# A change to a kernel

A Trainium2 kernel in raw Bass. Each change is traced through the code before it is run; then its result is given, and at the end why.

## The inputs

From the reference program:

~~~python
D_MODEL = 1024
BATCH = 1
SEQ = 256
DEPTH = 2
CHUNK = 64
Q_BLOCK = 128
EPS = 1e-6
N_MOD = 6
MLA_HEADS = 8
MLA_NOPE = 64
MLA_ROPE = 32
MLA_V = 64
Q_LORA = 256
KV_LORA = 128
ROPE_BASE = 10000.0
SB_HEADS = 8
SB_HEAD_DIM = 64
MLA_WIDTH = MLA_HEADS * MLA_V
SB_WIDTH = SB_HEADS * SB_HEAD_DIM
MIX_WIDTH = MLA_WIDTH + SB_WIDTH
IN_COLS = Q_LORA + KV_LORA + MLA_ROPE + 3 * SB_WIDTH
SPLIT_POINTS = (Q_LORA, Q_LORA + KV_LORA, Q_LORA + KV_LORA + MLA_ROPE,
                Q_LORA + KV_LORA + MLA_ROPE + SB_WIDTH,
                Q_LORA + KV_LORA + MLA_ROPE + 2 * SB_WIDTH)
D_FF = 2560
N_EXPERTS = 8
TOP_K = 2
D_FF_EXPERT = 3584
N_DENSE = (DEPTH + 1) // 2
N_MOE = DEPTH // 2
kernel_name = 'hymba_mla_stickbreaking_moe_adaln_chunk_causal'
_drawn_inputs = setup_inputs
def setup_inputs(seed: int = 0) -> dict:
    key = jax.random.key(seed)
    ks = jax.random.split(key, 24)
    f32 = jnp.float32
    def nrm(k, shape, scale):
        return jax.random.normal(k, shape, f32) * scale
    def gain(k, shape):
        return 1.0 + 0.1 * jax.random.normal(k, shape, f32)
    offset = jax.random.randint(ks[2], (BATCH, 1), 0, 64) * CHUNK
    positions = (offset + jnp.arange(SEQ, dtype=jnp.int32)[None, :]).astype(jnp.int32)
    return {
        'x': nrm(ks[0], (BATCH, SEQ, D_MODEL), 1.0),
        'c': nrm(ks[1], (BATCH, D_MODEL), 1.0),
        'positions': positions,
        'w_ada': nrm(ks[3], (DEPTH, D_MODEL, N_MOD * D_MODEL), 0.5 * D_MODEL ** -0.5),
        'b_ada': nrm(ks[4], (DEPTH, N_MOD * D_MODEL), 0.02),
        'g_mix': gain(ks[5], (DEPTH, D_MODEL)),
        'g_ffn': gain(ks[6], (DEPTH, D_MODEL)),
        'w_in': nrm(ks[7], (DEPTH, D_MODEL, IN_COLS), D_MODEL ** -0.5),
        'g_q_lat': gain(ks[8], (DEPTH, Q_LORA)),
        'w_uq': nrm(ks[9], (DEPTH, Q_LORA, MLA_HEADS * (MLA_NOPE + MLA_ROPE)), Q_LORA ** -0.5),
        'g_kv_lat': gain(ks[10], (DEPTH, KV_LORA)),
        'w_ukv': nrm(ks[11], (DEPTH, KV_LORA, MLA_HEADS * (MLA_NOPE + MLA_V)), KV_LORA ** -0.5),
        'g_grp_mla': gain(ks[12], (DEPTH, MLA_WIDTH)),
        'g_grp_sb': gain(ks[13], (DEPTH, SB_WIDTH)),
        'w_out': nrm(ks[14], (DEPTH, MIX_WIDTH, D_MODEL), MIX_WIDTH ** -0.5),
        'w_ff_gate': nrm(ks[15], (N_DENSE, D_MODEL, D_FF), D_MODEL ** -0.5),
        'w_ff_up': nrm(ks[16], (N_DENSE, D_MODEL, D_FF), D_MODEL ** -0.5),
        'w_ff_down': nrm(ks[17], (N_DENSE, D_FF, D_MODEL), D_FF ** -0.5),
        'w_router': nrm(ks[18], (N_MOE, D_MODEL, N_EXPERTS), D_MODEL ** -0.5),
        'b_router': nrm(ks[19], (N_MOE, N_EXPERTS), 0.01),
        'w_ex_gate': nrm(ks[20], (N_MOE, N_EXPERTS, D_MODEL, D_FF_EXPERT), D_MODEL ** -0.5),
        'w_ex_up': nrm(ks[21], (N_MOE, N_EXPERTS, D_MODEL, D_FF_EXPERT), D_MODEL ** -0.5),
        'w_ex_down': nrm(ks[22], (N_MOE, N_EXPERTS, D_FF_EXPERT, D_MODEL), D_FF_EXPERT ** -0.5),
        'g_final': gain(ks[23], (D_MODEL,)),
    }
def setup_inputs(seed=0):
    import zlib
    import numpy as np
    out = dict(_drawn_inputs(seed))
    spreads = {}
    factors = {'g_q_lat': 3.918, 'b_router': 7.861}
    for name, (base, spread) in spreads.items():
        noise = np.random.default_rng([zlib.crc32(name.encode()), seed]).standard_normal(out[name].shape)
        drawn = base * np.exp(spread * noise) if base else spread * noise
        out[name] = __import__('jax').numpy.asarray(drawn.astype(out[name].dtype))
    for name, factor in factors.items():
        out[name] = (out[name] * factor).astype(out[name].dtype)
    return out
~~~

## The kernel

This version passes the check below. Parts that the changes do not touch are left out, as marked.

~~~python
# ... lines 1 to 3 stand in the diff
import concourse.bass as bass
from concourse import mybir
ALU = mybir.AluOpType
ACT = mybir.ActivationFunctionType
AX = mybir.AxisListType
F32 = mybir.dt.float32
F32R = mybir.dt.float32r
I32 = mybir.dt.int32
U32 = mybir.dt.uint32
P = 128
EPS = 1e-6
CHUNK = 64
MASKED = -1e30
ROPE_BASE = 10000.0
# ... lines 18 to 23 stand in the diff
ROUND = 12582912.0
PI_IN = 3.1415925
def trunk_kernel(nc, x_in, c_in, positions, w_ada, b_ada, g_mix, g_ffn, w_in, g_q_lat, w_uq, g_kv_lat,
                 w_ukv, g_grp_mla, g_grp_sb, w_out, w_ff_gate, w_ff_up, w_ff_down, w_router, b_router,
                 w_ex_gate, w_ex_up, w_ex_down, g_final, out):
    L, D, _ = w_ada.shape
    T = x_in.shape[1]
    G = T // P
    KD = D // P
# ... lines 33 to 40 left out
    FF = w_ff_gate.shape[2]
    E, FE = w_ex_gate.shape[1], w_ex_gate.shape[3]
    FC, EC = FF // 512, FE // 512
# ... lines 44 to 53 left out
        for half in range(2):
# ... lines 55 to 72 left out
    order = ffn_order(EC)
    ff_order = ffn_order(FC)
    chunks = [(0, c) for c in range(12)] + [(1, c) for c in (0, 1, 2, 3, 6, 7, 8, 9, 4, 5, 10, 11)]
    IN_FF = range(10, 20)
# ... lines 77 to 82 left out
    for l in range(L):
# ... lines 84 to 92 left out
        for half in range(2):
# ... lines 94 to 114 left out
        if l == 0:
            n_ff = len(stream)
            done = 2 * IN_FF.start
# ... lines 118 to 124 left out
    N0 = len(stream)
# ... lines 126 to 130 left out
    units_of = {use: [n for n, s in enumerate(stream) if s[3] == use] for use in counts}
    S0 = counts["split"]
    NU = len(order)
    at = {u: j for j, u in enumerate(order)}
# ... lines 135 to 140 stand in the diff
        def sem(name):
            return ctx.enter_context(nc.semaphore(name))
        bank = [ctx.enter_context(nc.psum_tensor(f"bank{i}", [P, 512], F32)) for i in range(8)]
        raw = sb("raw", [P, RAW, UNIT])
        w_hi = sb("w_hi", [P, SPLIT, UNIT], F32R)
        w_lo = sb("w_lo", [P, SPLIT, UNIT], F32R)
# ... lines 147 to 155 left out
        h_lo = sb("h_lo", [P, KD, T], F32R)
        ident = sb("ident", [P, P])
        ones = sb("ones", [P, P])
        from_here = sb("from_here", [P, P])
# ... lines 160 to 165 stand in the diff
        mod = sb("mod", [P, L, 2, 2, KD])
        modt = sb("modt", [P, 2, KD])
        squares = sb("squares", [P, 4])
# ... lines 169 to 171 left out
        ring_sum = sb("ring_sum", [P, 2, 512])
# ... lines 173 to 206 left out
        norm_only.close()
        ff_sum = sb("ff_sum", [P, len(IN_FF), 512], where=ffn)
        ffn.close()
        moe = ExitStack()
# ... lines 211 to 219 stand in the diff
        acc = sb("acc", [P, G, D], where=moe)
        sel = sb("sel", [P, G, P], where=moe)
        sel_t = sb("sel_t", [P, T], F32R, where=moe)
        logits = sb("logits", [P, G, E], where=moe)
        logits_t = e_act[0:E, 0:T]
        top = sb("top", [P, G, 8], where=moe)
        topi = sb("topi", [P, G, 8], U32, where=moe)
        topf = sb("topf", [P, G, 8], where=moe)
        hot = sb("hot", [P, G, 2, E], where=moe)
# ... lines 229 to 235 stand in the diff
        full_i = sb("full_i", [P, 1], I32, where=moe)
        moe.close()
        pre = ExitStack()
        rows1 = sb("rows1", [P, P], where=pre)
# ... lines 240 to 248 left out
        unit_in = [sem(f"unit_in{i}") for i in range(RAW)]
        small_in = sem("small_in"); pos_in = sem("pos_in"); x_in_s = sem("x_in_s")
        bias_in = sem("bias_in"); router_in = sem("router_in"); final_in = sem("final_in")
        hi_done = sem("hi_done"); lo_done = sem("lo_done")
        split_used = sem("split_used"); plain_used = sem("plain_used")
# ... lines 254 to 260 left out
        cs_ready = sem("cs_ready"); w_done = sem("w_done"); stick_done = sem("stick_done"); pv_done = sem("pv_done")
        osb_done = sem("osb_done")
        latn_done = sem("latn_done"); lat_tp = sem("lat_tp"); latt_done = sem("latt_done")
        kv_act = sem("kv_act"); qtok_done = sem("qtok_done"); vmla_done = sem("vmla_done"); qkrot_done = sem("qkrot_done")
        qk_tp = sem("qk_tp"); qt_act = sem("qt_act"); qt_dve = sem("qt_dve")
        s_ready = sem("s_ready"); max_done = sem("max_done"); p_done = sem("p_done"); p_tp = sem("p_tp")
        pt_done = sem("pt_done"); mpv_done = sem("mpv_done"); omla_done = sem("omla_done")
        quarter_done = sem("quarter_done"); x_done = sem("x_done")
# ... lines 269 to 275 stand in the diff
        e_tp = sem("e_tp"); ehi_done = sem("ehi_done"); elo_done = sem("elo_done")
        ye_done = sem("ye_done"); yl_done = sem("yl_done"); sc_ready = sem("sc_ready"); acc_done = sem("acc_done")
        acc_zero = sem("acc_zero"); ye_end = sem("ye_end"); yl_end = sem("yl_end"); sc_end = sem("sc_end")
        acc_end = sem("acc_end"); fin_acc = sem("fin_acc"); fin_x = sem("fin_x"); fin_y = sem("fin_y")
        out_done = sem("out_done")
        act_own = sem("act_own"); dve_own = sem("dve_own"); pool_own = sem("pool_own")
        ONE_LAYER = 3
        block = ctx.enter_context(nc.Block())
        def unit_view(n):
            _, k, cols, _ = stream[n]
# ... lines 286 to 289 left out
        def _(sp):
# ... lines 291 to 311 left out
            for n in range(2, N0):
                if n == 10:
                    for part, t in ((2, gate_m), (5, gate_f)):
                        sp.dma_start(t[:, :], bias(0, part)).then_inc(bias_in, 16)
                if n == n_ff + 8:
                    sp.wait_ge(x_done, 4)
                    sp.dma_start(gate_m[:, :], bias(1, 2)).then_inc(bias_in, 16)
                if n == n_second + RAW + 1:
# ... lines 320 to 329 stand in the diff
                        dst = raw[:, slot, :].rearrange("p (k n) -> p k n", k=2)
                    else:
                        w = w_ex_gate if kind == "gate" else w_ex_up
                        src = w[0, bass.ds(e, 1), half * 512:(half + 1) * 512, c * 512:(c + 1) * 512].rearrange(
                            "o (k p) n -> p (o k) n", p=P)
                        dst = raw[:, slot, :].rearrange("p (k n) -> p k n", k=4)
                    sp.dma_start(dst, src).then_inc(unit_in[slot], 16)
            sp.dma_start(final_gain[:, :], g_final.rearrange("(o d) -> o d", o=1).to_broadcast([P, D])).then_inc(final_in, 16)
            sp.dma_start(wr[:, :, :], w_router[0].rearrange("(k p) e -> p k e", p=P)).then_inc(router_in, 16)
            sp.dma_start(br[:, :], b_router[0:1, :].to_broadcast([P, E])).then_inc(router_in, 16)
# ... lines 340 to 352 stand in the diff
            sp.wait_ge(out_done, 16 * G)
        @block.gpsimd
        def _(pool):
            n = 0
            for t in (ident, from_here, before, chunked, strict, ones, slot_no):
                if t is slot_no:
                    pool.iota(t[:, :], pattern=[[1, P]], base=0, channel_multiplier=0,
                              allow_small_or_imprecise_dtypes=True).then_inc(pool_own, 1)
# ... lines 361 to 367 left out
            pool.wait_ge(pool_own, n)
            pool.affine_select(out=ident[:, :], in_=ident[:, :], compare_op=ALU.not_equal, fill=1.0, base=0,
                               pattern=[[-1, P]], channel_multiplier=1).then_inc(consts, 1)
            pool.affine_select(out=from_here[:, :], in_=from_here[:, :], compare_op=ALU.is_ge, fill=0.0, base=0,
                               pattern=[[-1, P]], channel_multiplier=1).then_inc(consts, 1)
            pool.affine_select(out=before[:, :], in_=before[:, :], compare_op=ALU.is_gt, fill=0.0, base=0,
                               pattern=[[1, P]], channel_multiplier=-1).then_inc(consts, 1)
# ... lines 375 to 380 stand in the diff
        def _(act_e):
            own = [0]
            def link(ins):
                ins.then_inc(act_own, 1)
                own[0] += 1
                act_e.wait_ge(act_own, own[0])
            def hi(s):
                n = units_of["split"][s]
                words = stream[n][1] * stream[n][2]
# ... lines 390 to 409 left out
            for l in range(L):
# ... lines 411 to 531 left out
                if l == 0:
                    for j, (kind, c, half) in enumerate(ff_order):
                        if j >= FF_FIRST:
                            hi(s); s += 1
                        if (kind, half) == ("up", 1):
                            act_e.wait_ge(split_used, ends["gate", c])
                            if c > 0:
                                act_e.wait_ge(a_done, 2 * c)
                            for i in range(2):
                                act_e.activation(act[:, 2 * i:2 * i + 2, :], bank[i][:, :].rearrange("p (k t) -> p k t", t=T),
                                                 ACT.Silu).then_inc(silu_done, 1)
            act_e.wait_ge(rd_done, 1)
            act_e.activation(tw[:, :, 1], tw[:, :, 0], ACT.Exp).then_inc(re_done, 1)
# ... lines 545 to 594 stand in the diff
            act_e.preload_act_table_set(EXP_LN)
            for g in range(G):
                act_e.wait_ge(fin_x, 2 * g + 2)
# ... lines 598 to 600 left out
        def _(dve):
            own = [0]
            def link(ins):
                ins.then_inc(dve_own, 1)
                own[0] += 1
                dve.wait_ge(dve_own, own[0])
            def lo(s):
                n = units_of["split"][s]
                words = stream[n][1] * stream[n][2]
# ... lines 610 to 920 left out
            for g in range(G):
                ins = dve.max_index(topi[:, g, :], top[:, g, :], logits[:, g, :])
# ... lines 923 to 927 left out
            for g in range(G):
                for i in range(2):
                    ins = dve.tensor_scalar(hot[:, g, i, :], slot_no[:, 0:E], topf[:, g, i:i + 1], None, ALU.is_equal)
# ... lines 931 to 933 left out
            dve.tensor_tensor(chosen[:, :, :], hot[:, :, 0, :], hot[:, :, 1, :], ALU.add).then_inc(ch_done, 1)
# ... lines 935 to 937 left out
            link(dve.tensor_tensor(tw[:, :, 3], tw[:, :, 1], tw[:, :, 2], ALU.mult))
            for g in range(G):
                link(dve.tensor_scalar(comb[:, g, :], hot[:, g, 0, :], tw[:, g, 2:3], None, ALU.mult))
                link(dve.scalar_tensor_tensor(out=comb[:, g, :], in0=hot[:, g, 1, :], scalar=tw[:, g, 3:4],
# ... lines 942 to 955 stand in the diff
            def add_rows(i, done):
                g, half = i // 2, i % 2
# ... lines 958 to 1031 stand in the diff
            gb = gate_f[:, :].rearrange("p (o d) -> p o d", o=1).to_broadcast([P, G, D])
            dve.tensor_tensor(acc[:, :, :], acc[:, :, :], gb, ALU.mult).then_inc(fin_acc, 1)
            dve.wait_ge(fin_acc, 1)
            dve.tensor_tensor(x[:, :, :], x[:, :, :], acc[:, :, :], ALU.add).then_inc(fin_acc, 1)
# ... lines 1036 to 1039 left out
            for i in range(4):
                g, half = i // 2, i % 2
                cs = slice(half * 512, (half + 1) * 512)
# ... lines 1043 to 1054 left out
        def _(pe):
# ... lines 1056 to 1137 left out
            for l in range(L):
# ... lines 1139 to 1288 left out
                if l == 0:
                    for c in range(FC + 1):
# ... lines 1291 to 1297 left out
                        if c > 0:
                            pe.wait_ge(a_done, 2 * c)
                            cc = c - 1
                            for pair in range(2):
# ... lines 1302 to 1306 left out
                                for half in range(2):
                                    for g in range(G):
                                        for k in range(2):
                                            kk = 2 * pair + k
                                            cs = slice(half * 512, (half + 1) * 512)
# ... lines 1312 to 1328 left out
            o = lambda i: bank[5][:, i * E:(i + 1) * E]
            mm(o(0), before[:, :], chosen[:, 0, :], start=True, stop=True, skip_group_check=True)
            mm(o(1), before[:, :], chosen[:, 1, :], start=False, stop=False, skip_group_check=True)
# ... lines 1332 to 1346 stand in the diff
            def scatter(i, done):
                g, half = i // 2, i % 2
                for part in (ye_hi, ye_lo):
# ... lines 1350 to 1384 stand in the diff
                            cs = slice(half * 512, (half + 1) * 512)
                            last = product(bank[4 + half][:, :], e_hi[:, c % 2, kk, :], e_lo[:, c % 2, kk, :],
                                           wh[:, k, cs], wl[:, k, cs], c == 0 and kk == 0, c == EC - 1 and kk == 3)
# ... lines 1388 to 1406 stand in the diff
                        if c == EC - 1:
# ... lines 1408 to 1424 stand in the diff
            for i in range(4):
                if i >= 2:
                    pe.wait_ge(acc_end, i - 1)
# ... lines 1428 to 1431 left out
def kernel(**inputs):
# ... lines 1433 to 1440 left out
    shape = inputs["x"].shape
# ... lines 1442 to 1445 left out
~~~

## The check

Each version is built for the chip and then run in the instruction-level simulator with its race detector on. The run must end, and the outputs must be finite and agree with the reference within bounds. A version can fail by a data race, a semaphore race, a deadlock, NaN or inf, wrong values, a read of memory that it has not written, or a refusal by the build. The simulator fills memory that was never written with NaN and refuses most reads of bytes that still belong to an earlier tile.

## Change 1, to the kernel above

~~~diff
--- before.py
+++ after.py
@@ -1,3 +1,4 @@
+import math
 from contextlib import ExitStack
 from itertools import islice
 import numpy as np
@@ -18,6 +19,7 @@
 EXP_LN = "natural_log_exp_and_others"
 ABSENT = 4096.0
 RAW = 7
+HALF = 64
 SPLIT = 3
 UNIT = 2048
 TURN = (6.28125, float(np.float32(0.0019350051879882812)), float(2 * np.pi - 6.28125 - 0.0019350051879882812))
@@ -135,6 +137,8 @@
     def sb_heads(i):
         return [i, i + 2, i + 4, i + 6] if i < 2 else [4 * ((i - 2) // 2) + (i - 2) % 2 + a for a in (0, 2)]
     assert NU % RAW == 0 and NU % SPLIT == 0
+    SMALL = E // 2
+    COLS = 6
     with ExitStack() as ctx:
         def sb(name, shape, dt=F32, where=None):
             return (where or ctx).enter_context(nc.sbuf_tensor(name, shape, dt))
@@ -160,6 +164,7 @@
         before = sb("before", [P, P])
         strict = sb("strict", [P, T])
         chunked = sb("chunked", [P, T])
+        fold = sb("fold", [P, HALF])
         slot_no = sb("slot_no", [P, P])
         cols1 = sb("cols1", [P, P])
         cols2 = sb("cols2", [P, 32])
@@ -211,9 +216,15 @@
         hfm = sb("hfm", [P, KD, T], where=moe)
         e_act = sb("e_act", [P, 512], where=moe)
         e_hi = sb("e_hi", [P, 2, 4, P], F32R, where=moe)
+        in_small = ExitStack()
+        u_pre = sb("u_pre", [P, 512], where=in_small)
+        in_small.close()
         e_lo = sb("e_lo", [P, 2, 4, P], F32R, where=moe)
         hgf = sb("hgf", [P, KD, P], where=moe)
         hg_hi = sb("hg_hi", [P, KD, P], F32R, where=moe)
+        in_small = ExitStack()
+        f_act = sb("f_act", [P, 4, HALF], where=in_small)
+        in_small.close()
         hg_lo = sb("hg_lo", [P, KD, P], F32R, where=moe)
         ye_hi = sb("ye_hi", [P, D], F32R, where=moe)
         ye_lo = sb("ye_lo", [P, D], F32R, where=moe)
@@ -229,7 +240,8 @@
         tw = sb("tw", [P, G, 4], where=moe)
         chosen = sb("chosen", [P, G, E], where=moe)
         comb = sb("comb", [P, G, E], where=moe)
-        place = sb("place", [P, 2 * E + 1, 4], where=moe)
+        place = sb("place", [P, 2 * E + 1, COLS], where=moe)
+        order_i = sb("order_i", [P, E], I32, where=moe)
         now = sb("now", [P, 4], where=moe)
         w_before = sb("w_before", [P, G], where=moe)
         full = sb("full", [P, 1], where=moe)
@@ -269,7 +281,9 @@
         silu_done = sem("silu_done"); a_done = sem("a_done")
         lgt_ready = sem("lgt_ready"); lgt_done = sem("lgt_done"); lg_ready = sem("lg_ready")
         rd_done = sem("rd_done"); re_done = sem("re_done"); ch_done = sem("ch_done"); pos_ready = sem("pos_ready")
-        place_done = sem("place_done")
+        place_done = sem("place_done"); order_ready = sem("order_ready"); fold_ready = sem("fold_ready")
+        gate_kept = sem("gate_kept"); up_kept = sem("up_kept"); folded = sem("folded"); fsilu = sem("fsilu")
+        fact_done = sem("fact_done"); fhi_done = sem("fhi_done"); flo_done = sem("flo_done")
         sel_done = sem("sel_done"); hg_ready = sem("hg_ready"); hgf_done = sem("hgf_done"); hg_done = sem("hg_done")
         sw_tp = sem("sw_tp"); sw_done = sem("sw_done")
         esilu = sem("esilu"); ea_done = sem("ea_done")
@@ -320,10 +334,10 @@
                     sp.wait_ge(x_done, 8)
                     sp.dma_start(gate_f[:, :], bias(1, 5)).then_inc(bias_in, 16)
                 load(n)
-            def load_expert(q, e):
+            def load_expert(done, e):
                 for j, (kind, c, half) in enumerate(order):
                     slot = (N0 + j) % RAW
-                    sp.wait_ge(lo_done, q * NU + (S0 + j - RAW + 1))
+                    sp.wait_ge(lo_done, done + (S0 + j - RAW + 1))
                     if kind == "down":
                         r0 = c * 512 + half * 256
                         src = w_ex_down[0, bass.ds(e, 1), r0:r0 + 256, :].rearrange("o (k p) n -> p (o k) n", p=P)
@@ -340,13 +354,15 @@
             sp.wait_ge(plain_used, counts["pe"])
             sp.wait_ge(vec_used, counts["dve"])
             sp.wait_ge(lo_done, S0)
-            with sp.Fori(0, E) as q:
-                load_expert(q, q)
+            load_expert(0, 0)
+            sp.wait_ge(order_ready, 1)
+            with sp.Fori(1, E) as q:
+                load_expert(q * NU, sp.value_load(order_i[0:1, bass.ds(q, 1)], min_val=1, max_val=E - 1))
             sp.wait_ge(place_done, 1)
             more = sp.value_load(full_i[0:1, 0:1])
             with sp.If(more > P):
-                with sp.Fori(0, E) as e:
-                    load_expert(e + E, e)
+                with sp.Fori(0, E) as q:
+                    load_expert((q + E) * NU, sp.value_load(order_i[0:1, bass.ds(q, 1)], min_val=0, max_val=E - 1))
             for g in range(G):
                 sp.wait_ge(fin_y, g + 1)
                 sp.dma_start(out[0, g * P:(g + 1) * P, :], y[:, g, :]).then_inc(out_done, 16)
@@ -375,6 +391,11 @@
             pool.affine_select(out=strict[:, 0:P], in_=strict[:, 0:P], compare_op=ALU.is_gt, fill=MASKED, base=0,
                                pattern=[[1, P]], channel_multiplier=-1).then_inc(consts, 1)
             pool.memset(chunked[0:CHUNK, P + CHUNK:2 * P], MASKED).then_inc(consts, 1)
+            pool.memset(fold[:, :], 0.0).then_inc(pool_own, 1)
+            for i in range(2):
+                pool.wait_ge(pool_own, n + 1 + i)
+                pool.affine_select(out=fold[:, :], in_=fold[:, :], compare_op=ALU.not_equal, fill=1.0, base=-HALF * i,
+                                   pattern=[[-1, HALF]], channel_multiplier=1).then_inc(pool_own if i == 0 else fold_ready, 1)
             pool.wait_ge(x_done, 8 * L - 4)
             pool.memset(acc[:, :, :], 0.0).then_inc(acc_zero, 1)
         @block.scalar
@@ -545,50 +566,77 @@
             def evacuate_rows(done):
                 for i in range(2):
                     act_e.activation(ye_hi[:, i * 512:(i + 1) * 512], bank[4 + i][:, :], ACT.Copy).then_inc(done, 1)
-            def evacuate_gathered(q, half):
-                act_e.wait_ge(hg_ready, q * 2 + (half + 1))
+            def evacuate_gathered(N, half, cols):
+                act_e.wait_ge(hg_ready, N(2, half + 1))
                 for k in range(4 * half, 4 * half + 4):
-                    act_e.activation(hgf[:, k, :], bank[6 + k // 4][:, (k % 4) * P:(k % 4 + 1) * P], ACT.Identity,
+                    act_e.activation(hgf[:, k, 0:cols], bank[6 + k // 4][:, (k % 4) * P:(k % 4) * P + cols], ACT.Identity,
                                      bias=mod[:, 1, 1, 0, k:k + 1], scale=mod[:, 1, 1, 1, k:k + 1]).then_inc(hgf_done, 1)
-            def evacuate_selection(q):
-                act_e.wait_ge(sw_tp, q + 1)
+            def evacuate_selection(N):
+                act_e.wait_ge(sw_tp, N(1, 1))
                 act_e.activation(sel_t[:, :], bank[3][:, 0:T], ACT.Copy).then_inc(sw_done, 1)
-            def expert(q):
-                def hi_e(j):
-                    act_e.wait_ge(unit_in[(N0 + j) % RAW], q * (16 * NU // RAW) + 16 * ((N0 + j) // RAW + 1))
-                    act_e.wait_ge(split_used, q * NU + (S0 + j - SPLIT + 1))
-                    act_e.activation(w_hi[:, (S0 + j) % SPLIT, :], raw[:, (N0 + j) % RAW, :], ACT.Copy).then_inc(hi_done, 1)
+            def hi_of(N, j):
+                act_e.wait_ge(unit_in[(N0 + j) % RAW], N(16 * NU // RAW, 16 * ((N0 + j) // RAW + 1)))
+                act_e.wait_ge(split_used, N(NU, S0 + j - SPLIT + 1))
+                act_e.activation(w_hi[:, (S0 + j) % SPLIT, :], raw[:, (N0 + j) % RAW, :], ACT.Copy).then_inc(hi_done, 1)
+            def between_experts(N, j, cols):
+                if order[j] == ("gate", 0, 1):
+                    act_e.wait_ge(split_used, N(NU, S0))
+                    evacuate_rows(ye_done)
+                if order[j] == ("gate", 0, 0):
+                    evacuate_gathered(N, 0, cols)
+                    evacuate_gathered(N, 1, cols)
+                if order[j] == ("gate", 1, 0):
+                    evacuate_selection(N)
+            def large(N, M):
                 def silu(c):
-                    act_e.wait_ge(split_used, q * NU + (S0 + at["gate", c, 1] + 1))
+                    act_e.wait_ge(split_used, N(NU, S0 + at["gate", c, 1] + 1))
                     act_e.activation(e_act[:, :], bank[0][:, :], ACT.Silu).then_inc(esilu, 1)
                 def high_t(c):
-                    act_e.wait_ge(e_tp, q * EC + (c + 1))
+                    act_e.wait_ge(e_tp, M(EC, c + 1))
                     act_e.activation(e_hi[:, c % 2, :, :], bank[2][:, :].rearrange("p (k t) -> p k t", t=P),
                                      ACT.Copy).then_inc(ehi_done, 1)
                 for j, (kind, c, half) in enumerate(order):
-                    hi_e(j)
-                    if (kind, c, half) == ("gate", 0, 1):
-                        act_e.wait_ge(split_used, q * NU + S0)
-                        evacuate_rows(ye_done)
+                    hi_of(N, j)
+                    between_experts(N, j, P)
                     if (kind, half) == ("up", 1):
                         if c > 0:
                             high_t(c - 1)
                         silu(c)
-                    if (kind, c, half) == ("gate", 0, 0):
-                        evacuate_gathered(q, 0)
-                        evacuate_gathered(q, 1)
-                    if (kind, c, half) == ("gate", 1, 0):
-                        evacuate_selection(q)
                     if (kind, c, half) == ("down", EC - 1, 0):
                         high_t(EC - 1)
+            def small(N, M):
+                def keep_gate(c):
+                    act_e.wait_ge(split_used, N(NU, S0 + at["gate", c, 1] + 1))
+                    act_e.activation(e_act[:, :], bank[0][:, :], ACT.Copy).then_inc(gate_kept, 1)
+                def keep_up(c):
+                    act_e.wait_ge(split_used, N(NU, S0 + at["up", c, 1] + 1))
+                    act_e.activation(u_pre[:, :], bank[1][:, :], ACT.Copy).then_inc(up_kept, 1)
+                def silu_t(c):
+                    act_e.wait_ge(folded, M(EC, c + 1))
+                    act_e.activation(f_act[:, :, :], bank[2][:, 0:4 * HALF].rearrange("p (k t) -> p k t", t=HALF),
+                                     ACT.Silu).then_inc(fsilu, 1)
+                for j, (kind, c, half) in enumerate(order):
+                    hi_of(N, j)
+                    between_experts(N, j, HALF)
+                    if (kind, half) == ("up", 1):
+                        if c > 0:
+                            silu_t(c - 1)
+                        keep_gate(c)
+                    if (kind, c, half) == ("gate", 1, 1):
+                        keep_up(0)
+                    if (kind, half) == ("down", 1) and c + 1 < EC:
+                        keep_up(c + 1)
+                    if (kind, c, half) == ("down", EC - 1, 0):
+                        silu_t(EC - 1)
             act_e.preload_act_table(ACT.Silu)
-            with act_e.Fori(0, E) as q:
-                expert(q)
+            with act_e.Fori(0, SMALL) as p:
+                large(lambda per, n: p * (2 * per) + n, lambda per, n: p * per + n)
+                small(lambda per, n: p * (2 * per) + (per + n), lambda per, n: p * per + n)
             act_e.wait_ge(place_done, 1)
             more = act_e.value_load(full_i[0:1, 0:1])
             with act_e.If(more > P):
                 with act_e.Fori(E, 2 * E) as q:
-                    expert(q)
+                    large(lambda per, n: q * per + n, lambda per, n: q * per + (n - SMALL * per))
                 act_e.wait_ge(split_used, S0 + 2 * E * NU)
             act_e.wait_ge(split_used, S0 + E * NU)
             evacuate_rows(ye_end)
@@ -942,14 +990,35 @@
                                               in1=comb[:, g, :], op0=ALU.mult, op1=ALU.add))
             dve.wait_ge(pos_ready, 1)
             by_expert = lambda t: t.rearrange("p g e -> p e g")
-            slots = place[:, 0:E, 0:G]
+            words = [0]
+            def scratch(*shape):
+                n = math.prod(shape)
+                v = ring_sum[:, :, :].rearrange("p a n -> p (a n)")[:, words[0]:words[0] + n]
+                words[0] += n
+                names = "abc"[:len(shape)]
+                return v.rearrange(f"p ({' '.join(names)}) -> p {' '.join(names)}", **dict(zip(names, shape)))
+            table = scratch(E, COLS)
+            key = scratch(E)
+            under = scratch(E - 1, E - 1)
+            rank = scratch(E - 1)
+            spot = scratch(E - 1)
+            pick = scratch(E - 1, E - 1)
+            parts = scratch(E - 1, COLS, E - 1)
+            slots = table[:, :, 0:G]
+            counted = bank[5][:, 2 * E:3 * E]
             link(dve.scalar_tensor_tensor(out=slots, in0=by_expert(chosen[:, :, :]), scalar=-ABSENT,
                                           in1=bank[5][:, 0:G * E].rearrange("p (g e) -> p e g", g=G),
                                           op0=ALU.mult, op1=ALU.add))
             link(dve.tensor_scalar(slots, slots, ABSENT, None, ALU.add))
-            def select(slot):
-                for g in range(G):
-                    dve.tensor_scalar(sel[:, g, :], slot_no[:, :], slot[:, g:g + 1], None, ALU.is_equal).then_inc(sel_done, 1)
+            def select(slot, small):
+                for g in range(G):
+                    if small:
+                        dve.tensor_scalar(sel[:, g, :].rearrange("p (a c) -> p a c", a=2),
+                                          slot_no[:, 0:HALF].rearrange("p (o c) -> p o c", o=1).to_broadcast([P, 2, HALF]),
+                                          slot[:, g:g + 1], None, ALU.is_equal).then_inc(sel_done, 1)
+                    else:
+                        dve.tensor_scalar(sel[:, g, :], slot_no[:, :], slot[:, g:g + 1], None,
+                                          ALU.is_equal).then_inc(sel_done, 1)
             def low_rows(i, done):
                 c = slice(i * 512, (i + 1) * 512)
                 dve.tensor_tensor(ye_lo[:, c], bank[4 + i][:, :], ye_hi[:, c].bitcast(F32), ALU.subtract).then_inc(done, 1)
@@ -958,74 +1027,121 @@
                 a = acc[:, g, half * 512:(half + 1) * 512]
                 dve.scalar_tensor_tensor(out=a, in0=bank[6 + i % 2][:, :], scalar=w_before[:, g:g + 1], in1=a,
                                          op0=ALU.mult, op1=ALU.add).then_inc(done, 1)
-            def split_gathered(q):
+            def split_gathered(N, small):
                 for i in range(2):
-                    dve.wait_ge(hgf_done, q * KD + (4 * i + 4))
+                    dve.wait_ge(hgf_done, N(KD, 4 * i + 4))
                     part = slice(4 * i, 4 * i + 4)
-                    dve.tensor_copy(hg_hi[:, part, :], hgf[:, part, :]).then_inc(hg_done, 1)
-                    dve.wait_ge(hg_done, q * 4 + (2 * i + 1))
-                    dve.tensor_tensor(hg_lo[:, part, :], hgf[:, part, :], hg_hi[:, part, :].bitcast(F32),
-                                      ALU.subtract).then_inc(hg_done, 1)
-            link(dve.tensor_reduce(full[:, :], bank[5][:, 2 * E:3 * E], AX.X, ALU.max))
-            select(place[:, 0, :])
-            link(dve.tensor_scalar(place[:, E:2 * E, 0:G], slots, float(-P), None, ALU.add))
-            for r in range(2):
-                link(dve.tensor_copy(place[:, r * E:(r + 1) * E, 2:2 + G], by_expert(comb[:, :, :])))
+                    if small:
+                        h, l, src = hg_hi[:, part, 0:HALF], hg_hi[:, part, HALF:P], hgf[:, part, 0:HALF]
+                    else:
+                        h, l, src = hg_hi[:, part, :], hg_lo[:, part, :], hgf[:, part, :]
+                    dve.tensor_copy(h, src).then_inc(hg_done, 1)
+                    dve.wait_ge(hg_done, N(4, 2 * i + 1))
+                    dve.tensor_tensor(l, src, h.bitcast(F32), ALU.subtract).then_inc(hg_done, 1)
+            select(table[:, 0, :], False)
+            link(dve.tensor_copy(table[:, :, 2:4], by_expert(comb[:, :, :])))
+            link(dve.tensor_copy(table[:, :, 4], slot_no[:, 0:E]))
+            link(dve.tensor_copy(table[:, :, 5], counted))
+            link(dve.scalar_tensor_tensor(out=key, in0=counted, scalar=float(E), in1=slot_no[:, 0:E], op0=ALU.mult,
+                                          op1=ALU.add))
+            n7 = E - 1
+            across_row = lambda v: v.rearrange("p (o f) -> p o f", o=1).to_broadcast([P, n7, n7])
+            across_col = lambda v: v.rearrange("p (e o) -> p e o", o=1).to_broadcast([P, n7, n7])
+            link(dve.tensor_tensor(under, across_row(key[:, 1:E]), across_col(key[:, 1:E]), ALU.is_lt))
+            link(dve.tensor_reduce(rank, under, AX.X, ALU.add))
+            link(dve.tensor_scalar(spot, rank, SMALL - 0.5, 1.0 - E, ALU.is_ge, ALU.mult))
+            link(dve.scalar_tensor_tensor(out=spot, in0=rank, scalar=2.0, in1=spot, op0=ALU.mult, op1=ALU.add))
+            link(dve.tensor_tensor(pick, across_row(spot), across_col(slot_no[:, 0:n7]), ALU.is_equal))
+            for j in range(COLS):
+                ins = dve.tensor_tensor(parts[:, :, j, :], pick, across_row(table[:, 1:E, j]), ALU.mult)
+                own[0] += 1
+                ins.then_inc(dve_own, 1)
+            dve.wait_ge(dve_own, own[0])
+            link(dve.tensor_reduce(place[:, 1:E, :], parts, AX.X, ALU.add))
+            link(dve.tensor_copy(place[:, 0, :], table[:, 0, :]))
+            dve.tensor_copy(order_i[:, :], place[:, 0:E, 4]).then_inc(order_ready, 1)
+            link(dve.tensor_copy(place[:, E:2 * E, :], place[:, 0:E, :]))
+            for i, cap in enumerate((P, HALF)):
+                link(dve.tensor_scalar(place[:, E + i:2 * E:2, 0:G], place[:, i:E:2, 0:G], float(-cap), None, ALU.add))
             link(dve.memset(place[:, 2 * E, :], ABSENT))
-            link(dve.tensor_copy(now[:, :], place[:, 0, :]))
+            link(dve.tensor_copy(now[:, :], place[:, 0, 0:4]))
+            link(dve.tensor_tensor(full[:, :], place[:, 0, 5:6], place[:, E - 2, 5:6], ALU.max))
+            link(dve.scalar_tensor_tensor(out=full[:, :], in0=place[:, E - 1, 5:6], scalar=float(P // HALF), in1=full[:, :],
+                                          op0=ALU.mult, op1=ALU.max))
             dve.tensor_scalar(sel_t[:, :], strict[:, :], 0.0, None, ALU.mult).then_inc(sw_done, 1)
             link(dve.memset(w_before[:, :], 0.0))
             dve.tensor_copy(full_i[:, :], full[:, :]).then_inc(place_done, 1)
             base = own[0]
             dve.wait_ge(acc_zero, 1)
-            def expert(q):
-                def lo_e(j):
-                    dve.wait_ge(hi_done, q * NU + (S0 + j + 1))
-                    sl = (S0 + j) % SPLIT
-                    dve.tensor_tensor(w_lo[:, sl, :], raw[:, (N0 + j) % RAW, :], w_hi[:, sl, :].bitcast(F32),
-                                      ALU.subtract).then_inc(lo_done, 1)
+            def lo_of(N, j):
+                dve.wait_ge(hi_done, N(NU, S0 + j + 1))
+                sl = (S0 + j) % SPLIT
+                dve.tensor_tensor(w_lo[:, sl, :], raw[:, (N0 + j) % RAW, :], w_hi[:, sl, :].bitcast(F32),
+                                  ALU.subtract).then_inc(lo_done, 1)
+            def between_experts(N, j, small, following, next_small):
+                if order[j] == ("gate", 0, 0):
+                    split_gathered(N, small)
+                if order[j] == ("gate", 0, 1):
+                    for i in range(2):
+                        dve.wait_ge(ye_done, N(2, i + 1))
+                        low_rows(i, yl_done)
+                if order[j] == ("up", 0, 0):
+                    for i in range(4):
+                        dve.wait_ge(sc_ready, N(4, i + 1))
+                        add_rows(i, acc_done)
+                if order[j] == ("down", 3, 1):
+                    dve.wait_ge(acc_done, N(4, 4))
+                    dve.tensor_copy(w_before[:, :], now[:, 2:4]).then_inc(dve_own, 1)
+                    dve.wait_ge(dve_own, N(2, base + 1))
+                    dve.tensor_copy(now[:, :], place[:, bass.ds(following, 1), 0:4]).then_inc(dve_own, 1)
+                    dve.wait_ge(dve_own, N(2, base + 2))
+                    select(now, next_small)
+            def large(N, M, following, next_small):
                 def gated(c):
-                    dve.wait_ge(esilu, q * EC + (c + 1))
-                    dve.wait_ge(split_used, q * NU + (S0 + at["up", c, 1] + 1))
+                    dve.wait_ge(esilu, M(EC, c + 1))
+                    dve.wait_ge(split_used, N(NU, S0 + at["up", c, 1] + 1))
                     dve.tensor_tensor(e_act[:, :], e_act[:, :], bank[1][:, :], ALU.mult).then_inc(ea_done, 1)
                 def low_t(c):
-                    dve.wait_ge(ehi_done, q * EC + (c + 1))
+                    dve.wait_ge(ehi_done, M(EC, c + 1))
                     dve.tensor_tensor(e_lo[:, c % 2, :, :], bank[2][:, :].rearrange("p (k t) -> p k t", t=P),
                                       e_hi[:, c % 2, :, :].bitcast(F32), ALU.subtract).then_inc(elo_done, 1)
                 for j, (kind, c, half) in enumerate(order):
-                    lo_e(j)
-                    if (kind, c, half) == ("gate", 0, 0):
-                        split_gathered(q)
-                    if (kind, c, half) == ("gate", 0, 1):
-                        for i in range(2):
-                            dve.wait_ge(ye_done, q * 2 + (i + 1))
-                            low_rows(i, yl_done)
-                    if (kind, c, half) == ("up", 0, 0):
-                        for i in range(4):
-                            dve.wait_ge(sc_ready, q * 4 + (i + 1))
-                            add_rows(i, acc_done)
+                    lo_of(N, j)
+                    between_experts(N, j, False, following, next_small)
                     if (kind, half) == ("up", 1) and c > 0:
                         low_t(c - 1)
                     if (kind, c, half) == ("gate", 1, 1):
                         gated(0)
-                    if (kind, c, half) == ("down", 3, 1):
-                        dve.wait_ge(acc_done, q * 4 + 4)
-                        dve.tensor_copy(w_before[:, :], now[:, 2:4]).then_inc(dve_own, 1)
-                        dve.wait_ge(dve_own, q * 2 + (base + 1))
-                        dve.tensor_copy(now[:, :], place[:, bass.ds(q + 1, 1), :]).then_inc(dve_own, 1)
-                        dve.wait_ge(dve_own, q * 2 + (base + 2))
-                        select(now)
                     if (kind, half) == ("down", 1) and c + 1 < EC:
                         gated(c + 1)
                     if (kind, c, half) == ("down", EC - 1, 0):
                         low_t(EC - 1)
-            with dve.Fori(0, E) as q:
-                expert(q)
+            def small(N, M, following):
+                def gated_t(c):
+                    dve.wait_ge(fsilu, M(EC, c + 1))
+                    dve.tensor_tensor(f_act[:, :, :], f_act[:, :, :],
+                                      bank[2][:, 4 * HALF:8 * HALF].rearrange("p (k t) -> p k t", t=HALF),
+                                      ALU.mult).then_inc(fact_done, 1)
+                    dve.wait_ge(fact_done, M(EC, c + 1))
+                    h, l = e_hi[:, c % 2, :, 0:HALF], e_hi[:, c % 2, :, HALF:P]
+                    dve.tensor_copy(h, f_act[:, :, :]).then_inc(fhi_done, 1)
+                    dve.wait_ge(fhi_done, M(EC, c + 1))
+                    dve.tensor_tensor(l, f_act[:, :, :], h.bitcast(F32), ALU.subtract).then_inc(flo_done, 1)
+                for j, (kind, c, half) in enumerate(order):
+                    lo_of(N, j)
+                    between_experts(N, j, True, following, False)
+                    if (kind, half) == ("up", 1) and c > 0:
+                        gated_t(c - 1)
+                    if (kind, c, half) == ("down", EC - 1, 0):
+                        gated_t(EC - 1)
+            with dve.Fori(0, SMALL) as p:
+                large(lambda per, n: p * (2 * per) + n, lambda per, n: p * per + n, p * 2 + 1, True)
+                small(lambda per, n: p * (2 * per) + (per + n), lambda per, n: p * per + n, p * 2 + 2)
             dve.wait_ge(place_done, 1)
             more = dve.value_load(full_i[0:1, 0:1])
             with dve.If(more > P):
                 with dve.Fori(E, 2 * E) as q:
-                    expert(q)
+                    large(lambda per, n: q * per + n, lambda per, n: q * per + (n - SMALL * per), q + 1, False)
                 dve.wait_ge(acc_done, 8 * E)
             dve.wait_ge(acc_done, 4 * E)
             dve.wait_ge(gate_done, 8)
@@ -1332,15 +1448,16 @@
             mm(o(1), ones[:, :], chosen[:, 0, :], start=False, stop=True, skip_group_check=True)
             mm(o(2), ones[:, :], chosen[:, 0, :], start=False, stop=False, skip_group_check=True)
             mm(o(2), ones[:, :], chosen[:, 1, :], start=False, stop=True, skip_group_check=True).then_inc(pos_ready, 1)
-            def gather(q):
-                pe.wait_ge(sel_done, q * 2 + 2)
+            def gather(N, small):
+                cols = HALF if small else P
+                pe.wait_ge(sel_done, N(2, 2))
                 for k in range(KD):
                     for g in range(G):
-                        last = mm(bank[6 + k // 4][:, (k % 4) * P:(k % 4 + 1) * P], y[:, g, k * P:(k + 1) * P], sel[:, g, :],
-                                  start=(k % 4 == 0 and g == 0), stop=g == 1, skip_group_check=True)
+                        last = mm(bank[6 + k // 4][:, (k % 4) * P:(k % 4) * P + cols], y[:, g, k * P:(k + 1) * P],
+                                  sel[:, g, 0:cols], start=(k % 4 == 0 and g == 0), stop=g == 1, skip_group_check=True)
                     if k % 4 == 3:
                         last.then_inc(hg_ready, 1)
-            def selection_t(q):
+            def selection_t():
                 for g in range(G):
                     last = pe.transpose(bank[3][:, g * P:(g + 1) * P], sel[:, g, :], ident[:, :])
                 last.then_inc(sw_tp, 1)
@@ -1350,35 +1467,47 @@
                     last = mm(bank[6 + i % 2][:, :], sel_t[:, g * P:(g + 1) * P], part[:, half * 512:(half + 1) * 512],
                               start=part is ye_hi, stop=part is ye_lo, skip_group_check=True)
                 last.then_inc(done, 1)
-            gather(0)
-            def expert(q):
-                def unit(kind, c, half):
-                    j = at[(kind, c, half)]
-                    pe.wait_ge(lo_done, q * NU + (S0 + j + 1))
-                    sl = (S0 + j) % SPLIT
-                    k = 2 if kind == "down" else 4
-                    f = lambda w: w[:, sl, :].rearrange("p (k n) -> p k n", k=k)
-                    return f(w_hi), f(w_lo)
+            gather(lambda per, n: n, False)
+            pe.wait_ge(fold_ready, 1)
+            def unit(N, kind, c, half):
+                j = at[(kind, c, half)]
+                pe.wait_ge(lo_done, N(NU, S0 + j + 1))
+                sl = (S0 + j) % SPLIT
+                k = 2 if kind == "down" else 4
+                f = lambda w: w[:, sl, :].rearrange("p (k n) -> p k n", k=k)
+                return f(w_hi), f(w_lo)
+            def add_last_expert(N):
+                pe.wait_ge(yl_done, N(2, 2))
+                pe.wait_ge(sw_done, N(1, 1))
+                for i in range(4):
+                    if i >= 2:
+                        pe.wait_ge(acc_done, N(4, i - 1))
+                    scatter(i, sc_ready)
+                selection_t()
+            def gather_next(N, small):
+                pe.wait_ge(acc_done, N(4, 4))
+                gather(lambda per, n: N(per, per + n), small)
+            def large(N, M, next_small):
                 def into(kind, c, b):
                     for half in range(2):
-                        wh, wl = unit(kind, c, half)
+                        wh, wl = unit(N, kind, c, half)
                         if (kind, c) == ("gate", 0):
-                            pe.wait_ge(hg_done, q * 4 + (2 * half + 2))
+                            pe.wait_ge(hg_done, N(4, 2 * half + 2))
                         for k in range(4):
                             kk = 4 * half + k
                             last = product(bank[b][:, :], hg_hi[:, kk, :], hg_lo[:, kk, :], wh[:, k, :], wl[:, k, :],
                                            kk == 0, kk == 7)
                         last.then_inc(split_used, 1)
                 def act_t(c):
-                    pe.wait_ge(ea_done, q * EC + (c + 1))
+                    pe.wait_ge(ea_done, M(EC, c + 1))
                     if c > 0:
-                        pe.wait_ge(elo_done, q * EC + c)
+                        pe.wait_ge(elo_done, M(EC, c))
                     for a in range(4):
                         last = pe.transpose(bank[2][:, a * P:(a + 1) * P], e_act[:, a * P:(a + 1) * P], ident[:, :])
                     last.then_inc(e_tp, 1)
                 def down(c, pair):
-                    pe.wait_ge(elo_done, q * EC + (c + 1))
-                    wh, wl = unit("down", c, pair)
+                    pe.wait_ge(elo_done, M(EC, c + 1))
+                    wh, wl = unit(N, "down", c, pair)
                     for half in range(2):
                         for k in range(2):
                             kk = 2 * pair + k
@@ -1388,19 +1517,13 @@
                     last.then_inc(split_used, 1)
                 for c in range(EC):
                     if c > 0:
-                        pe.wait_ge(esilu, q * EC + c)
+                        pe.wait_ge(esilu, M(EC, c))
                     into("gate", c, 0)
                     if c == 0:
-                        pe.wait_ge(yl_done, q * 2 + 2)
-                        pe.wait_ge(sw_done, q + 1)
-                        for i in range(4):
-                            if i >= 2:
-                                pe.wait_ge(acc_done, q * 4 + (i - 1))
-                            scatter(i, sc_ready)
-                        selection_t(q)
+                        add_last_expert(N)
                     else:
                         act_t(c - 1)
-                        pe.wait_ge(ea_done, q * EC + c)
+                        pe.wait_ge(ea_done, M(EC, c))
                     into("up", c, 1)
                     if c > 0:
                         down(c - 1, 0)
@@ -1408,17 +1531,70 @@
                             act_t(EC - 1)
                         down(c - 1, 1)
                     if c == EC - 2:
-                        pe.wait_ge(acc_done, q * 4 + 4)
-                        gather(q + 1)
+                        gather_next(N, next_small)
                 down(EC - 1, 0)
                 down(EC - 1, 1)
-            with pe.Fori(0, E) as q:
-                expert(q)
+            def small(N, M):
+                def into(kind, c, b):
+                    for half in range(2):
+                        wh, wl = unit(N, kind, c, half)
+                        if (kind, c) == ("gate", 0):
+                            pe.wait_ge(hg_done, N(4, 2 * half + 2))
+                        for k in range(4):
+                            kk = 4 * half + k
+                            mm(bank[b][:, :], hg_hi[:, kk, :], wh[:, k, :], start=kk == 0, stop=False, skip_group_check=True)
+                            last = mm(bank[b][:, :], hg_hi[:, kk, :], wl[:, k, :], start=False, stop=kk == 7,
+                                      skip_group_check=True)
+                        last.then_inc(split_used, 1)
+                def fold_t(c):
+                    pe.wait_ge(gate_kept, M(EC, c + 1))
+                    pe.wait_ge(up_kept, M(EC, c + 1))
+                    if c > 0:
+                        pe.wait_ge(flo_done, M(EC, c))
+                    for i, pre in enumerate((e_act, u_pre)):
+                        for a in range(4):
+                            o = (4 * i + a) * HALF
+                            last = mm(bank[2][:, o:o + HALF], pre[:, a * P:(a + 1) * P], fold[:, :], start=(i, a) == (0, 0),
+                                      stop=True, skip_group_check=True)
+                    last.then_inc(folded, 1)
+                def down(c, pair):
+                    pe.wait_ge(flo_done, M(EC, c + 1))
+                    wh, wl = unit(N, "down", c, pair)
+                    for half in range(2):
+                        for k in range(2):
+                            kk = 2 * pair + k
+                            cs = slice(half * 512, (half + 1) * 512)
+                            mm(bank[4 + half][:, :], e_hi[:, c % 2, kk, :], wh[:, k, cs], start=c == 0 and kk == 0,
+                               stop=False, skip_group_check=True)
+                            last = mm(bank[4 + half][:, :], e_hi[:, c % 2, kk, :], wl[:, k, cs], start=False,
+                                      stop=c == EC - 1 and kk == 3, skip_group_check=True)
+                    last.then_inc(split_used, 1)
+                for c in range(EC):
+                    if c > 0:
+                        pe.wait_ge(gate_kept, M(EC, c))
+                    into("gate", c, 0)
+                    if c == 0:
+                        add_last_expert(N)
+                    else:
+                        fold_t(c - 1)
+                    into("up", c, 1)
+                    if c > 0:
+                        down(c - 1, 0)
+                        if c == EC - 1:
+                            fold_t(EC - 1)
+                        down(c - 1, 1)
+                    if c == EC - 2:
+                        gather_next(N, False)
+                down(EC - 1, 0)
+                down(EC - 1, 1)
+            with pe.Fori(0, SMALL) as p:
+                large(lambda per, n: p * (2 * per) + n, lambda per, n: p * per + n, True)
+                small(lambda per, n: p * (2 * per) + (per + n), lambda per, n: p * per + n)
             pe.wait_ge(place_done, 1)
             more = pe.value_load(full_i[0:1, 0:1])
             with pe.If(more > P):
                 with pe.Fori(E, 2 * E) as q:
-                    expert(q)
+                    large(lambda per, n: q * per + n, lambda per, n: q * per + (n - SMALL * per), False)
                 pe.wait_ge(sw_done, 2 * E + 1)
             pe.wait_ge(sw_done, E + 1)
             pe.wait_ge(yl_end, 2)
~~~

### Trace

1. The diff, in order.
   - Header: `math`, `HALF = 64`, `SMALL = E // 2` = 4, `COLS = 6`.
   - SBUF: `fold` [P,64], `u_pre` under `e_lo`, `f_act` under `hg_lo`, `place` widened to 6 columns, `order_i`.
   - Nine semaphores.
   - SP: the expert index comes from `order_i`.
   - Pool: builds `fold`.
   - ACT: `large` and `small` experts in pairs.
   - DVE: sorting in `ring_sum` scratch, duplicated selection, split halves, `gated_t`.
   - PE: `small` with hi and lo packed in one stationary operand, `fold_t`, parameterised waits.

2. Pool. After `memset(fold)`, `pool_own` is n+1. The first select waits n+1 and raises it to n+2. The second waits n+2 and raises `fold_ready`. The selects fill 1 where p-c = 0 and p-c = 64. PE waits `fold_ready` before any use. Closed.

3. Scratch. Words: 48+8+49+7+7+49+294 = 462 of the 1024 in `ring_sum`. Each view is written before it is read, and `link` or the `dve_own` wait separates producer and consumer, the six `parts` writes included. Earlier users of `ring_sum` are in left-out lines. `pos_ready` comes from a late PE matmul, and DVE issues in order.

4. Does the ranking give a permutation? `under[a,f] = key[f] < key[a]`, so `rank` is 0..6, and keys are unique because of `slot_no`. `spot = 2*rank - 7*(rank >= 3.5)` gives 0,2,4,6,1,3,5. Rows are 1+spot: ranks 0..3 land on rows 1,3,5,7 (small), ranks 4..6 on rows 2,4,6 (large), and expert 0 on row 0. `parts[a,j,f]` summed over f yields the right row. `order_i` is therefore 1..7 for q >= 1, within `min_val=1`.

5. Overflow. Rows E+i subtract 128 for even and 64 for odd. `full` is the maximum of row 0, row 6 and twice row 7, which are the largest counts of each class. A small expert has rank at most 3, so four experts carry at least its count. With 512 assignments its count is at most 128, under 64+128. The second pass with `large` covers it.

6. Counters. Large uses p*2*per+n, small adds per. With NU = 42, p = 0: 0 and 42; p = 1: 84 and 126; p = 3: 252 and 294. That equals q*NU. For M, each class counts p*7+n. In the second pass q = 8 gives 56-28 = 28 = four large experts. `gather_next` waits `sel_done` at 4 after expert 0 and at 6 after expert 1, the old (q+1)*2+2. `dve_own` uses base plus 2 per expert. `following` runs 1,2,..,8, then q+1 up to 16, the last row of `place`.

7. Small arithmetic. `sel` holds two copies of 64 columns, and gather uses columns 0:64. `hg_hi` holds hi in 0:64 and lo in 64:128. Bank 0 then has hi rows and lo rows. `pre^T @ fold` adds them per feature, giving 64 columns for each of 8 blocks. Only (0,0) starts, so the bits of the rest of bank 2 are clear and the other blocks overwrite, per the Trainium skill's PSUM page. The down result again has two row halves, and the duplicated `sel_t` sums them. Correct.

8. Banks 0, 1 and 2 in small. `into("gate",c,0)` waits `gate_kept` c. `into("up",c,1)` follows `fold_t(c-1)`, which waited `up_kept` c. `fold_t(c)` waits `flo_done` c, after both readers of bank 2. From large to small, PE has waited `ea_done` 7 and `elo_done` 7. From small to large, it has waited `gate_kept`, `up_kept` and `flo_done` at 7. All ordered.

9. SBUF reuse. `keep_gate(c)` and `keep_up(c)` follow ACT's `silu_t(c-1)` wait on `folded`, so the PE reads are over. `u_pre` is 2048 B under the 4096 B `e_lo`. Large's PE reads precede small's `split_used`, and large's `low_t(0)` comes after `e_tp`, behind the old PE reads. `f_act`: ACT writes after `folded`, behind `flo_done`. DVE's later write of `hg_lo` follows its own reads behind its own wait on `hg_done`, which a later DVE copy raises. `gated_t(c)` overwrites `e_hi[c % 2]` only after `folded` c+1, which PE issues after down(c-2). Does `hg_hi` get overwritten while gate/up 6 still reads it? `lo_of` at j=0 needs `hi_done`, and ACT needs `split_used` at S0-2 of that expert, so up 6 is finished.

10. Deadlock. Small, c=1: PE's gate 1 needs `gate_kept` 1, given at ACT's unit (up,0,1). `fold_t(0)` needs `up_kept` 1, given at (gate,1,1), whose own wait is on (up,0,1). Last trip: `fold_t(6)` needs `up_kept` 7, given at (down,5,1). `hi_of` there needs units only through (up,6,0), and `keep_up(6)` needs (up,6,1), all before `fold_t(6)` on PE. `silu_t(6)` at (down,6,0) then finds `folded`. `flo_done` 6 comes at (up,6,1). No cycle.

11. The moved read of bank 5. Formerly the reduce of `bank[5][:, 2E:3E]` preceded `select`. Now `select(table[:, 0, :], False)` comes first, and `table[:, :, 5]` and `key` read bank 5 afterwards. PE's first write there is down(0), behind `lo_done` increments after those reads, so it is ordered. ACT's `evacuate_rows(ye_done)` also reads bank 5, gated by `hg_ready` and `split_used` S0, neither of which comes after the `counted` reads. It is read against read, and no data can change. The Trainium skill's PSUM page does say that simultaneous ACT and DVE reads of one bank collide. ACT must first sit through 32 gather matmuls, eight evacuations and 2048-wide splits, while DVE has four tiny operations left. Actual overlap is remote, though no semaphore forbids it.

12. Build rules. The new stepped slices `place[:, E + i:2 * E:2, 0:G]` stay in bounds (8..14, 9..15). Each vector instruction has at most one PSUM input. Pool touches SBUF only. Growth is a few hundred bytes.

13. Weighing. Counts, numerics and reuse all close. The riskiest access is the late `counted` read of bank 5 against ACT's evacuation, unordered but read-only and far apart in time; the PE write to bank 5 is closed by `pe.wait_ge(lo_done, ...)`. Smaller doubts are the stepped slices and the register-indexed `value_load`. The forecast is a pass.

Verdict before the run: it passes the check (chance of passing: 77 in 100).

### Result

The version failed with a data race.

~~~text
PsumBankConflict: PSUM bank conflict (core 0): Activation READ(bank5) and the earlier DVE READ(bank5) both use PSUM bank 5, partitions 0-31, and nothing orders them: the earlier instruction is DVE instruction #567 and engine Activation is only synchronized with DVE instructions through #563.
Prior Instruction I-3648 : DVE TensorScalarPtr wait:S[dve_own]>=250 out=[dt.float32@ring_sum_set+48:[[1024, 128], [1, 8]]] in=[dt.float32@bank5_set+16:[[512, 128], [1, 8]], 8, dt.float32@slot_no_set:[[128, 128], [1, 8]]] op0=AluOpType.mult reverse0=False op1=AluOpType.add reverse1=False apply_transpose=False is_tensor_scalar_addr=False is_scalar_tensor_tensor=True is_tensor_tensor_scan=False negate_second_output=False  update:S[dve_own]++1
Current Instruction I-1615 : ACT Activation out=[dt.float32r@ye_hi_set+512:[[1024, 128], [1, 512]]] in=[dt.float32@bank5_set:[[512, 128], [1, 512]], 0, 1, 0] func=ActivationFunctionType.Copy  update:S[ye_done]++1
~~~

## Trying a fix

Step 11 found it: DVE #567 is the `key` instruction reading `counted`, bank 5 columns 16-23; ACT's `evacuate_rows(ye_done)` reads the bank, ordered only through #563, the second `select`. The `table[:, :, 5]` copy is exposed too. Both reads must precede `select`, whose `sel_done` ACT already follows.

~~~diff
--- before.py
+++ after.py
@@ -1039,10 +1039,10 @@
                     dve.wait_ge(hg_done, N(4, 2 * i + 1))
                     dve.tensor_tensor(l, src, h.bitcast(F32), ALU.subtract).then_inc(hg_done, 1)
+            link(dve.tensor_copy(table[:, :, 5], counted))
+            link(dve.scalar_tensor_tensor(out=key, in0=counted, scalar=float(E), in1=slot_no[:, 0:E], op0=ALU.mult,
+                                          op1=ALU.add))
             select(table[:, 0, :], False)
             link(dve.tensor_copy(table[:, :, 2:4], by_expert(comb[:, :, :])))
             link(dve.tensor_copy(table[:, :, 4], slot_no[:, 0:E]))
-            link(dve.tensor_copy(table[:, :, 5], counted))
-            link(dve.scalar_tensor_tensor(out=key, in0=counted, scalar=float(E), in1=slot_no[:, 0:E], op0=ALU.mult,
-                                          op1=ALU.add))
             n7 = E - 1
             across_row = lambda v: v.rearrange("p (o f) -> p o f", o=1).to_broadcast([P, n7, n7])
~~~

Both `counted` reads now complete through `link` before `sel_done` rises; PE's gather waits for that, and ACT waits for `hg_ready`, so its read of bank 5 comes later. No operand changes, and `own[0]`, hence `base`, keeps its value. Nothing new is allocated. The remaining risk is a second fault, in the small expert's banks, shared SBUF bytes or numerics, that stopped runs never reached; the recounted waits there close. Chance of passing: 85 in 100.

The patched version passed the check.

The pass confirms the order: both `counted` reads now complete before `select` raises `sel_done`, so the patch cures the fault. The patch is one hunk that moves the two reads together. The simulator ran it, and the patched version was not run on a chip. The first gather's release now waits for two more small DVE instructions; the sorting, the small experts and the rest of the change stay. No other printed place needs the same mend.

## Why change 1 failed

The deciding rule is the message's, and the Trainium skill's PSUM page agrees: two engines that access one bank and quadrant at the same time collide, reads against reads included, giving error 1004 and mostly wrong read data. Before the change, the `counted` columns' reduce stood before `select(place[:, 0, :])`, so `sel_done` covered it. A chip is exposed too if the reads coincide; that timing was not run.

The trace in hindsight. Step 11 went wrong in its judgement. It found the exact pair and saw that neither `hg_ready` nor `split_used` S0 comes after the `counted` reads. It then assumed "read against read, and no data can change", against the PSUM page it cited in the next sentence, and let an estimated distance in time stand in for a semaphore.

The same step counts 32 gather matmuls; KD = 8 times G = 2 makes 16 `mm` calls. Step 13 repeats the error by calling the pair "unordered but read-only" and still forecasting a pass. PE's later write to bank 5 was correctly closed through `lo_done`, and the patched version needed no more than the earlier place for the two reads.

To carry over. When a change moves a PSUM access past the instruction whose semaphore releases another engine, check that the other engine's next access to the same bank and quadrant is still ordered behind it, even if both only read. Distance in time is no order.
